# A change to a kernel

A Trainium2 kernel in raw Bass. Each change is traced through the code before it is run; then its result is given, and at the end why.

## The inputs

From the reference program:

~~~python
D_MODEL = 1024
BATCH = 1
SEQ = 512
DEPTH = 1
ATTN_HEADS = 8
ATTN_HEAD_DIM = 64
ATTN_WIDTH = ATTN_HEADS * ATTN_HEAD_DIM
GMLP_GROUPS = 8
GMLP_GROUP_DIM = 64
GMLP_WIDTH = GMLP_GROUPS * GMLP_GROUP_DIM
MIX_WIDTH = ATTN_WIDTH + GMLP_WIDTH
IN_COLS = 3 * ATTN_WIDTH + 2 * GMLP_WIDTH
Q_BLOCK = 128
GMLP_CHUNK = 128
PEER_HEADS = 8
PEER_N_KEYS = 128
PEER_N_EXPERTS = PEER_N_KEYS * PEER_N_KEYS
PEER_QUERY_DIM = 256
PEER_HALF = PEER_QUERY_DIM // 2
PEER_TOPK = 16
PEER_TOKEN_BLOCK = 128
PLE_DIM = 256
LN_EPS = 1e-5
DEEPNORM_ALPHA = (2.0 * DEPTH) ** 0.25
DEEPNORM_BETA = (8.0 * DEPTH) ** -0.25
kernel_name = "hybrid_sb_attn_gmlp_peer_deepnorm"
_drawn_inputs = setup_inputs
def setup_inputs(seed: int = 0) -> dict:
    key = jax.random.key(seed)
    ks = jax.random.split(key, 24)
    f32 = jnp.float32
    n = lambda k, shape, s: jax.random.normal(k, shape, f32) * s
    L = DEPTH
    return {
        "x": n(ks[0], (BATCH, SEQ, D_MODEL), 1.0),
        "p": n(ks[1], (DEPTH, BATCH, SEQ, PLE_DIM), 1.0),
        "w_in": n(ks[2], (L, D_MODEL, IN_COLS), D_MODEL ** -0.5),
        "attn_out_g": 1.0 + n(ks[3], (L, ATTN_WIDTH), 0.05),
        "gmlp_vn_g": 1.0 + n(ks[4], (L, GMLP_WIDTH), 0.05),
        "gmlp_vn_b": n(ks[5], (L, GMLP_WIDTH), 0.02),
        "gmlp_ws": n(ks[6], (L, GMLP_GROUPS, GMLP_CHUNK, GMLP_CHUNK), GMLP_CHUNK ** -0.5),
        "gmlp_bs": 1.0 + n(ks[7], (L, GMLP_GROUPS, GMLP_CHUNK), 0.1),
        "gmlp_out_g": 1.0 + n(ks[8], (L, GMLP_WIDTH), 0.05),
        "w_out": n(ks[9], (L, MIX_WIDTH, D_MODEL), MIX_WIDTH ** -0.5 * DEEPNORM_BETA),
        "ln1_g": 1.0 + n(ks[10], (L, D_MODEL), 0.05),
        "ln1_b": n(ks[11], (L, D_MODEL), 0.02),
        "peer_wq": n(ks[12], (L, D_MODEL, PEER_HEADS * PEER_QUERY_DIM), D_MODEL ** -0.5),
        "peer_subkeys": n(ks[13], (L, PEER_HEADS, 2, PEER_N_KEYS, PEER_HALF), PEER_HALF ** -0.5),
        "peer_u": n(ks[14], (L, PEER_N_EXPERTS, D_MODEL), D_MODEL ** -0.5),
        "peer_v": n(ks[15], (L, PEER_N_EXPERTS, D_MODEL), DEEPNORM_BETA),
        "ln2_g": 1.0 + n(ks[16], (L, D_MODEL), 0.05),
        "ln2_b": n(ks[17], (L, D_MODEL), 0.02),
        "ple_wproj": n(ks[18], (L, PLE_DIM, D_MODEL), PLE_DIM ** -0.5 * DEEPNORM_BETA),
        "ple_wgate": n(ks[19], (L, D_MODEL, D_MODEL), D_MODEL ** -0.5),
        "ple_bgate": n(ks[20], (L, D_MODEL), 0.02),
        "ln3_g": 1.0 + n(ks[21], (L, D_MODEL), 0.05),
        "ln3_b": n(ks[22], (L, D_MODEL), 0.02),
    }
def setup_inputs(seed=0):
    import zlib
    import numpy as np
    out = dict(_drawn_inputs(seed))
    spreads = {}
    factors = {'gmlp_vn_b': 3.793, 'ln2_b': 2.969, 'ple_bgate': 29.207, 'ln3_b': 2.835}
    for name, (base, spread) in spreads.items():
        noise = np.random.default_rng([zlib.crc32(name.encode()), seed]).standard_normal(out[name].shape)
        drawn = base * np.exp(spread * noise) if base else spread * noise
        out[name] = __import__('jax').numpy.asarray(drawn.astype(out[name].dtype))
    for name, factor in factors.items():
        out[name] = (out[name] * factor).astype(out[name].dtype)
    return out
~~~

## The kernel

This version passes the check below. Parts that the changes do not touch are left out, as marked.

~~~python
import math
from contextlib import ExitStack
import numpy as np
import concourse.bass as bass
from concourse import mybir
FP32 = mybir.dt.float32
U32 = mybir.dt.uint32
I32 = mybir.dt.int32
ALU = mybir.AluOpType
ACT = mybir.ActivationFunctionType
AX = mybir.AxisListType
P = 128
D = 1024
S = 512
NT = S // P
KD = D // P
AH, DH = 8, 64
AW = AH * DH
G = 8
WB = AW // P
PH, TOPK, NKEY = 8, 16, 128
QD = 256
# ... lines 23 to 32 left out
HALF = D // 2
REST = S - P
# ... lines 35 to 44 stand in the diff
for _u in range(NU):
    RUN.append(0 if _u == 0 else RUN[-1] + (UNITS[_u][0] != UNITS[_u - 1][0]))
NR = RUN[-1] + 1
# ... lines 48 to 70 stand in the diff
           (19, 20), (21, 22), (23, 24), (25, 27), (28, 29), (30, 32), (33, 35))
NP = len(PIECES)
# ... lines 73 to 77 left out
BATCHES = ([(0, range(8)), (1, range(4)), (1, range(4, 8))]
# ... lines 79 to 85 left out
OUT_PARTS = {
    1: dict(p1=1, p2=3, p3=6, p4=7, rms=1, a1=4, a2=5,
            s0=8, a3=9, a4=9, s1=9, mv=11, n0=13, n1=14),
    2: dict(p1=1, p2=2, p3=3, p4=10, rms=1, a1=4, a2=6,
            s0=7, a3=7, a4=14, s1=14, mv=14, n0=15, n1=19),
# ... lines 91 to 97 stand in the diff
    return 5 if m == 0 else 2
def av_bank(m):
    return 1 if m == 0 else 4
def piece_of(t, i):
    return NP + 7 * (t - 1) + i
# ... lines 103 to 106 left out
        self.sem, self.n = sem, 0
# ... lines 108 to 110 left out
def build(nc, a, out):
    ctx = ExitStack()
    with ctx:
        def sb(name, shape, dt=FP32):
            return ctx.enter_context(nc.sbuf_tensor(name, shape, dt))
        def sem(name):
            return ctx.enter_context(nc.semaphore(name))
        ident = sb("ident", [P, P])
        neg_tri = sb("neg_tri", [P, P])
        neg_one = sb("neg_one", [P, P])
        neg_mask = sb("neg_mask", [P, P])
# ... lines 122 to 124 left out
        arena = sb("arena", [P, 50688])
# ... lines 126 to 144 left out
        qs = sb("qs", [P, QD])
# ... lines 146 to 164 left out
        at = [0]
        def take(n):
            at[0] += n
            return arena[:, at[0] - n:at[0]]
        ring = take(RING * 2 * D)
        w_k, w_q, w_v, w_gu = take(4096), take(4096), take(4096), take(4096)
        w_late = arena[:, at[0] - 8192:at[0]]
        subk = take(PH * 2 * NKEY)
# ... lines 173 to 179 stand in the diff
        gv_flat = take(3 * AW)
        vn_g, vn_b = take(AW), take(AW)
        ln1_g, ln1_b = take(D), take(D)
        rows = ring.rearrange("p (r n) -> p r n", r=RING)
        late_sum = rows[:, LATE % RING, PART:2 * D]
# ... lines 185 to 200 left out
        fix0T = cands[0:2, 0:P]
        pre_rows = cands[0:2, P:3 * P]
# ... lines 203 to 209 stand in the diff
        w_outG = w_gu.rearrange("p (c n) -> p c n", c=WB)
        kT = kT_flat.rearrange("p (b s) -> p b s", b=WB)
        v_tok = v_flat.rearrange("p (t c) -> p t c", t=NT)
        wsT = v_flat[:, AW:AW + G * P].rearrange("p (g t) -> p g t", g=G)
        bs_b = v_flat[:, AW + G * P:].rearrange("p (b t) -> p b t", b=WB)
        xT_0 = x1T_0.rearrange("p (k n) -> p k n", k=KD)
# ... lines 216 to 239 stand in the diff
        psf = ps[:, :, :].rearrange("p b n -> p (b n)")
        def pair(b):
            return psf[:, b * 512:b * 512 + D]
# ... lines 243 to 261 left out
        subk0_in = sem("subk0_in")
        wout0_in = [sem(f"wout0_in{i}") for i in range(5)]
# ... lines 264 to 270 stand in the diff
        l_masked = sem("l_masked")
        a_masked = sem("a_masked")
# ... lines 273 to 282 left out
        z_done = sem("z_done")
# ... lines 284 to 287 left out
        av_done = sem("av_done")
        attn_sq = sem("attn_sq")
        attn_kept = sem("attn_kept")
        gm_ready = sem("gm_ready")
        gm_sq = sem("gm_sq")
# ... lines 293 to 305 left out
        x_scaled = sem("x_scaled")
# ... lines 307 to 318 left out
        piece_done = sem("piece_done")
# ... lines 320 to 322 left out
        q_done = sem("q_done")
        qs_ready = sem("qs_ready")
        score_done = sem("score_done")
        score_used = sem("score_used")
# ... lines 327 to 339 left out
        run_added = sem("run_added")
# ... lines 341 to 343 left out
        cols_kept = sem("cols_kept")
        sums_done = sem("sums_done")
# ... lines 346 to 348 left out
        mean_spread = sem("mean_spread")
        bias_spread = sem("bias_spread")
# ... lines 351 to 356 stand in the diff
        embedding_done = sem("embedding_done")
        gate_ready = sem("gate_ready")
# ... lines 359 to 365 left out
        def _(sp):
# ... lines 367 to 371 left out
            def load_gv():
                sp.dma_start(ring[:, 12288:12288 + AW * GV_RING], a["w_gv"][:, 0:AW * GV_RING]).then_inc(wgv_in[0], 16)
# ... lines 374 to 388 left out
            sp.dma_start(rows0[0:KD, :], a["ln1_g"][0, :].rearrange("(k n) -> k n", k=KD)).then_inc(small_in, 16)
            sp.dma_start(rows0[KD:2 * KD, :], a["ln1_b"][0, :].rearrange("(k n) -> k n", k=KD)).then_inc(small_in, 16)
            sp.dma_start(rows0[2 * KD:, :], a["gmlp_bs"][0]).then_inc(small_in, 16)
            sp.dma_start(wsT, a["wsT"][:, :, :]).then_inc(ws_in, 16)
            sp.dma_start(vn_g, a["gmlp_vn_g"][0, :].partition_broadcast(P)).then_inc(vn_in, 16)
            sp.dma_start(vn_b, a["gmlp_vn_b"][0, :].partition_broadcast(P)).then_inc(vn_in, 16)
            for j in range(2):
                part = slice(j * 2048, (j + 1) * 2048)
                sp.dma_start(w_v[:, part], a["w_v"][:, part]).then_inc(wv_in[j], 16)
# ... lines 398 to 404 stand in the diff
            sp.dma_start(ln1_g, a["ln1_g"][0, :].partition_broadcast(P)).then_inc(ln1_in, 16)
            sp.dma_start(ln1_b, a["ln1_b"][0, :].partition_broadcast(P)).then_inc(ln1_in, 16)
            sp.dma_start(xT, a["xT"][:, :, P:S]).then_inc(xT_in, 16)
            sp.dma_start(subk[:, 2 * NKEY:], a["subk"][:, 2 * NKEY:]).then_inc(subk_in, 16)
            for half in range(2):
                sp.dma_start(bs_b[half * DH:(half + 1) * DH, :, :],
                             a["gmlp_bs"][0].rearrange("(b h) t -> h b t", h=2)[half]
# ... lines 412 to 429 stand in the diff
                    sp.dma_start(out[0, t * P:(t + 1) * P, j * HALF:(j + 1) * HALF],
                                 x2[t][:, j * HALF:(j + 1) * HALF]).then_inc(out_done, 16)
            for u in range(1, 6):
                load_wq(u)
            sp.wait_ge(piece_done, 13)
            sp.dma_start(w_outG, a["w_out"][:, 4:8, :]).then_inc(wout_in[1], 16)
# ... lines 436 to 453 stand in the diff
                store(TAILS[i], i)
            sp.wait_ge(out_done, 2 * 16 * NT)
        @block.gpsimd
        def _(pool):
            nc.gpsimd.memset(ident[:, :], 0.0).then_inc(const_ready, 1)
            nc.gpsimd.memset(neg_tri[:, :], -1.0).then_inc(const_ready, 1)
            nc.gpsimd.memset(neg_one[:, :], -1.0).then_inc(const_ready, 1)
            nc.gpsimd.memset(neg_mask[:, :], MASKED).then_inc(const_ready, 1)
# ... lines 462 to 507 left out
        def _(pe):
            mm = nc.tensor.matmul
# ... lines 510 to 641 left out
            def sum_squares(bank, squares, c):
                for b in range(WB):
                    i = mm(ps[:, bank, c:c + 1], squares[:, b, :], ones[:, :], start=(b == 0), stop=(b == WB - 1))
                return i
# ... lines 646 to 659 left out
            def x_transposes(t, j):
                if j == 0:
                    pe.wait_ge(attn_kept, X_AFTER[t] + 1)
                else:
                    pe.wait_ge(x_scaled, 2 * t)
# ... lines 665 to 679 stand in the diff
                               x1T[t][:, k, :], start=(k == 0), stop=(k == KD - 1))
# ... lines 681 to 689 stand in the diff
            for _ in range(2):
                mm(blocks(7), neg_one[:, :], neg_one[:, :].unsqueeze(1).to_broadcast([P, WB, P]), start=True, stop=True,
                   skip_group_check=True)
            pe.wait_ge(const_ready, 9)
            for j in range(2):
                pe.wait_ge(x0_in[j], 16)
                transposes(5 + j, x1_0, j).then_inc(x0_tr, 1)
# ... lines 697 to 701 left out
            project_0(0, w_k, wk_in, KD // 2, KD).then_inc(proj_done, 1)
            project_0(1, w_q, wqp_in, 0, KD).then_inc(proj_done, 1)
# ... lines 704 to 743 left out
            for c in range(WB):
                if c != 1:
                    pe.wait_ge(wout0_in[(2, 2, 3, 4)[c]], 16)
                for j in range(2):
                    i = mm(ps[:, 5 + j, :], gmT[0][:, c, :], w_out0[:, 4 + c, j * HALF:(j + 1) * HALF],
                           start=False, stop=(c == WB - 1), skip_group_check=True)
                    if c == WB - 1:
                        i.then_inc(out0_done, 1)
# ... lines 752 to 758 stand in the diff
                    for k in range(4 * j, 4 * j + 4):
                        if half == 0:
                            pe.wait_ge(pre_kept, k + 1)
                        i = mm(ps[:, 5 + half, 0:P + 2], wq[0][k][:, half * P:(half + 1) * P], pre_T[:, k, :],
                               start=(k == 0), stop=(k == KD - 1), skip_group_check=True)
                    if j == 1:
                        i.then_inc(query0_done if half == 0 else q_done, 1)
# ... lines 766 to 776 left out
            for half in range(2):
                pe.wait_ge(pre_rows_kept, half + 1)
                mm(ps[:, half, 0:NKEY], fix0T, pre_rows[:, half * NKEY:(half + 1) * NKEY], start=False, stop=True,
                   skip_group_check=True).then_inc(half0_done if half == 0 else score_done, 1)
# ... lines 781 to 787 left out
            for j in range(2):
                pe.wait_ge(x1_ready, j + 1)
                transposes(5 + j, x1_0, j).then_inc(x1T0_tr, 1)
            project_gv(2, x_cols(1), GV_RING, KD).then_inc(proj_done, 1)
            def piece_half(p, half):
# ... lines 793 to 802 left out
                if half == 1:
                    i.then_inc(piece_done, 1)
            def out_piece(t, i):
                p = piece_of(t, i)
                bank = piece_bank(p)
                wait_taken(p - 2)
                if i == 0:
# ... lines 810 to 816 stand in the diff
                        pe.wait_ge(wout_in[1], 16)
                    project_half(bank, gmT[t], w_outG, i // 2).then_inc(piece_done, 1)
                elif i in (2, 4):
# ... lines 820 to 822 left out
                    project_half(bank, attnT[t], w_outA, i // 2 - 1).then_inc(piece_done, 1)
# ... lines 824 to 846 stand in the diff
                if k0 == KD - 2:
                    mm(ps[0:2, 4 + j, :], iota16[0:1, 0:2], b_gate[0:1, j * HALF:(j + 1) * HALF],
                       start=False, stop=True, skip_group_check=True).then_inc(sums_done, 1)
            def y_transposes(i):
                t = TAILS[i]
                if i == 0:
# ... lines 853 to 858 stand in the diff
            def gate_product(i, c0, c1, k0, k1, bank, place=0):
                t = TAILS[i]
# ... lines 861 to 865 left out
                if k1 == KD:
                    m.then_inc(gate_done, 1)
            def spread_mean():
                pe.wait_ge(sums_kept, 1)
                pe.wait_ge(picks_ready, 2)
                for j in range(2):
                    k = mm(ps[:, 4 + j, :], picks[:, 0, :], sum_rows[:, j * HALF:(j + 1) * HALF], start=True, stop=True)
                k.then_inc(mean_spread, 1)
# ... lines 874 to 886 stand in the diff
                    for half in range(2):
                        if step == HALF_AT[p][half]:
                            piece_half(p, half)
                for t in range(1, NT):
# ... lines 891 to 900 left out
                for t in range(1, NT):
# ... lines 902 to 908 left out
                            out_piece(t, i)
# ... lines 910 to 918 stand in the diff
                    if step == SUMS_AT + k:
                        weight_sums(k // 4, k % 4 * 2)
                if step == SPREAD_SUMS_AT:
# ... lines 922 to 945 left out
            def combine(u, c):
                r = RUN[u]
                first = c == 0 and (u == 0 or RUN[u - 1] != r)
                last = c == TOPK - 1 and u == RUN_END[r]
# ... lines 950 to 966 left out
            for u in range(NU):
                for c in range(TOPK):
                    combine(u, c)
                    if u == 0 and c == 0:
                        query(1)
                    if u == 0 and c == 1:
                        pe.wait_ge(subk_in, 16)
                        key_scores(1)
# ... lines 975 to 982 stand in the diff
                        background(u * NG + c // 2)
            last = NT - 1
            quarters = [(c * QD, (c + 1) * QD, (6, 7, run_bank(NR - 1), run_bank(NR - 1) + 1)[c]) for c in range(4)]
            pe.wait_ge(ple_used, 2 * last)
            pe.wait_ge(score_used, NU)
            pe.wait_ge(run_added, NR + 1)
            for c, (c0, c1, bank) in enumerate(quarters):
                if c == 1:
                    transposes(4, acc[last], 0).then_inc(y_tr, 1)
                    pe.wait_ge(late_added, TOPK - LATE)
                    transposes(5, late_sum, 0).then_inc(last_summed, 1)
                if c == 2:
                    pe.wait_ge(run_added, NR + 2)
                    transposes(5, acc[last], 1).then_inc(y_tr, 1)
# ... lines 997 to 1000 left out
        def _(act):
            fn = nc.scalar.activation
# ... lines 1003 to 1010 left out
            def log_terms(m):
# ... lines 1012 to 1015 left out
                fn(e[:, :, 0:w], e[:, :, 0:w], ACT.Exp, scale=-1.0).then_inc(act_at, 1)
                act.wait_ge(act_at, 2 * m + 2)
                fn(e[:, :, 0:w], e[:, :, 0:w], ACT.Ln, bias=1.0).then_inc(log_ready, 1)
            def exp_args(m):
# ... lines 1020 to 1023 left out
                fn(e[:, :, 0:w], ps[:, z_bank(m):z_bank(m) + 2, 0:w], ACT.Exp).then_inc(a_ready, 1)
            def square_attn(m):
# ... lines 1026 to 1028 left out
                act.wait_ge(av_done, m + 1)
                if m in (3, 7):
                    act.wait_ge(piece_done, piece_of(t - 1, 0) + 1)
                fn(asq[:, p0:p0 + np_, :], blocks(av_bank(m))[:, 0:np_, :], ACT.Square).then_inc(attn_sq, 1)
            def square_gm(t):
# ... lines 1034 to 1040 stand in the diff
            def scale_x(t, j):
                act.wait_ge(x_tr, 2 * (t - 1) + j + 1)
                fn(x1[t][:, 4 * j:4 * j + 4, :], blocks(4), ACT.Copy, scale=ALPHA).then_inc(x_scaled, 1)
            def keep_gv(t):
# ... lines 1045 to 1053 stand in the diff
                fn(expv[:, i, :], best[:, i, :], ACT.Exp, bias=negmax[:, i:i + 1],
                   accum_out=esum[:, i:i + 1]).then_inc(exp_ready, 1)
            def keep_x1T(t, j):
                dst = x1T[t][:, 4 * j:4 * j + 4, :]
                if t == 0:
                    act.wait_ge(x1T0_tr, j + 1)
                    fn(dst, blocks(5 + j), ACT.Copy).then_inc(x1T_ready, 1)
                else:
                    p = piece_of(t, 5 + j)
                    act.wait_ge(piece_done, p + 1)
                    if t == 1 and j == 0:
                        act.wait_ge(gm_ready, NT)
                    fn(dst, blocks(piece_bank(p)), ACT.Copy).then_inc(piece_taken[p % 2], 1)
            act.preload_act_table_set("natural_log_exp_and_others")
            act.wait_ge(x0_tr, 1)
            fn(xT_0[:, 0:WB, :], blocks(5), ACT.Copy).then_inc(xT0_kept[0], 1)
            act.wait_ge(proj_done, 2)
            fn(q_tok0, ps[:, 1, :], ACT.Copy, scale=QSCALE).then_inc(q0_tok, 1)
            act.wait_ge(q0_tr, 1)
            fn(q_0, blocks(4), ACT.Copy).then_inc(q0_kept, 1)
# ... lines 1074 to 1088 left out
            for k in range(KD):
                act.wait_ge(pre_tr, k // 4 + 1)
                fn(pre_T[:, k, 0:P], ps[:, (4, 7)[k // 4], k % 4 * P:(k % 4 + 1) * P], ACT.Copy,
                   scale=ln1_cols[:, k:k + 1]).then_inc(pre_kept, 1)
            for half in range(2):
                act.wait_ge(q_done if half else query0_done, 1)
                fn(pre_q[:, half, :], ps[:, 5 + half, 0:P + 2], ACT.Copy).then_inc(pre_q_kept, 1)
                if half == 0:
                    act.wait_ge(pre_rows_done, 1)
                    fn(pre_rows[:, 0:NKEY], ps[0:2, 2, 0:NKEY], ACT.Copy).then_inc(pre_rows_kept, 1)
            act.wait_ge(fix0_tr, 1)
            fn(fix0T, ps[0:2, 4, 0:P], ACT.Copy).then_inc(fix0_kept, 1)
            act.wait_ge(pre_rows_done, 2)
            fn(pre_rows[:, NKEY:2 * NKEY], ps[0:2, 2, NKEY:2 * NKEY], ACT.Copy).then_inc(pre_rows_kept, 1)
# ... lines 1103 to 1106 left out
            def keep_piece(p):
                kind, b = PIECES[p]
                act.wait_ge(piece_done, p + 1)
                src = ps[:, piece_bank(p), 0:REST].rearrange("p (t n) -> p t n", t=3)
                if kind == "q":
# ... lines 1112 to 1120 stand in the diff
            def keep_bias(j):
                act.wait_ge(bias_spread, j + 1)
                fn(gate_bias[:, j * HALF:(j + 1) * HALF], ps[:, 6, :], ACT.Copy).then_inc(bias_kept, 1)
            def keep_columns():
                act.wait_ge(cols_done, 1)
                fn(gcols[:, :, :], ps[:, 6, 0:2 * KD].rearrange("p (i k) -> p k i", i=2), ACT.Copy).then_inc(cols_kept, 1)
            def gate_sigmoid(i, n, c0, c1):
                act.wait_ge(gate_arg, 2 * i + n + 1)
                fn(gate[:, c0:c1], gate[:, c0:c1], ACT.Sigmoid).then_inc(gate_ready, 1)
            def activate(u, g):
# ... lines 1131 to 1136 left out
                fn(gel[:, i, cols], hid[:, i, cols], ACT.Gelu).then_inc(gel_ready, 1)
# ... lines 1138 to 1145 left out
                if ends:
                    c = cols.stop
                    act.wait_ge(dots_done, NU * TOPK)
                    fn(gel[:, i, c:c + 1], hid[:, i, c:c + 1], ACT.Gelu).then_inc(gel_ready, 1)
                    act.wait_ge(gel_ready, NU * NG + 1)
                    fn(actv[:, i, c:c + 1], gel[:, i, c:c + 1], ACT.Copy, scale=gates[:, i, c:c + 1])\
                        .then_inc(actv_ready, 1)
            def background(step):
# ... lines 1154 to 1165 left out
                        if step == out_step(t, f"n{j}") + 2:
                            keep_x1T(t, j)
# ... lines 1168 to 1176 stand in the diff
                    keep_sums()
                for j in range(2):
                    if step == SPREAD_SUMS_AT + 3 + 4 * j:
                        keep_bias(j)
                for i in range(NT - 1):
# ... lines 1182 to 1198 left out
            for u in range(NU):
                for g in range(NG):
                    activate(u, g)
                    if u == 0 and g < NT - 1:
# ... lines 1203 to 1210 stand in the diff
                act.wait_ge(last_var, i + 1)
                fn(rtmp[:, 0:1], var_e[:, 0:1], ACT.Sqrt).then_inc(last_root, 1)
# ... lines 1213 to 1217 left out
        def _(dve):
# ... lines 1219 to 1510 left out
            def add_run(r):
                t = RUN_TILE[r]
                dve.wait_ge(slot_free, (RUN_END[r] + 1) * TOPK)
                if RUN_TILE.index(t) == r:
                    v.scalar_tensor_tensor(out=acc[t], in0=x1T_flat[t], scalar=ALPHA, in1=pair(run_bank(r)),
                                           op0=ALU.mult, op1=ALU.add).then_inc(run_added, 1)
                else:
                    v.tensor_tensor(acc[t], pair(run_bank(r)), acc[t], ALU.add).then_inc(run_added, 1)
            def add_half(j, bank):
                half = acc[NT - 1][:, j * HALF:(j + 1) * HALF]
                v.tensor_tensor(half, ps[:, bank, :], half, ALU.add).then_inc(run_added, 1)
            def add_late(c):
# ... lines 1523 to 1525 left out
                dve.wait_ge(actv_ready, (NU - 1) * TOPK + c + 1)
                if c == LATE:
                    v.tensor_scalar(r, r, weight, None, ALU.mult).then_inc(late_added, 1)
                else:
                    dve.wait_ge(late_added, c - LATE)
                    v.scalar_tensor_tensor(out=late_sum, in0=r, scalar=weight, in1=late_sum, op0=ALU.mult, op1=ALU.add)\
# ... lines 1532 to 1538 stand in the diff
            def pick_rows():
                for i, factor in enumerate((1.0 / D, -1.0)):
                    v.tensor_scalar(picks[:, i, :], neg_one[0:2, :], ident[0:2, i:i + 1], factor, ALU.mult, ALU.mult)\
# ... lines 1542 to 1547 left out
            def gate_args(i, n, c0, c1, bank):
                dve.wait_ge(gate_done, 2 * i + n + 1)
                v.scalar_tensor_tensor(out=gate[:, c0:c1], in0=ps[:, bank, 0:c1 - c0], scalar=rstd[:, 0:1],
                                       in1=gate_bias[:, c0:c1], op0=ALU.mult, op1=ALU.add).then_inc(gate_arg, 1)
# ... lines 1552 to 1559 left out
            def add_embedding(i, n, c0, c1, bank, place, chunk):
                part = gate[:, c0:c1]
                dst = x2[TAILS[i]][:, c0:c1]
# ... lines 1563 to 1571 left out
            def background(at_step):
# ... lines 1573 to 1617 left out
                for i in range(NT - 1):
# ... lines 1619 to 1627 left out
                    if at_step == b + GATE_ARG:
                        gate_args(i, 0, 0, HALF, 6)
                        gate_args(i, 1, HALF, D, 4)
                    if at_step == b + ADD_0:
                        add_embedding(i, 0, 0, HALF, 5, 0, 0)
                    if at_step == b + ADD_1:
                        add_embedding(i, 1, HALF, D, 6, 0, 1)
# ... lines 1635 to 1640 stand in the diff
                for g in range(NG):
                    if u == 1 and g == 0:
                        norm_gates(1)
# ... lines 1644 to 1650 stand in the diff
                        if g in (first, first + 1):
# ... lines 1652 to 1660 left out
                    if u == NU - 1 and g == 6:
                        dve.wait_ge(slot_free, (NU - 1) * TOPK + LATE)
                        add_half(1, run_bank(NR - 1) + 1)
                    background(u * NG + g)
            last = NT - 1
            free = 2 - run_bank(NR - 1)
            c, i = TOPK - 1, (NU - 1) % 4
            dve.wait_ge(gel_ready, NU * NG + 1)
# ... lines 1669 to 1734 left out
~~~

## The check

Each version is built for the chip and then run in the instruction-level simulator with its race detector on. The run must end, and the outputs must be finite and agree with the reference within bounds. A version can fail by a data race, a semaphore race, a deadlock, NaN or inf, wrong values, a read of memory that it has not written, or a refusal by the build. The simulator fills memory that was never written with NaN and refuses most reads of bytes that still belong to an earlier tile.

## Change 1, to the kernel above

~~~diff
--- before.py
+++ after.py
@@ -35,10 +35,11 @@
 LATE = TOPK - 5
 GV_RING = 5
 PART = D + HALF
-UNITS = ([(0, h, 0) for h in range(PH)]
-         + [(1, 7, 0), (1, 6, 0), (1, 5, 0), (1, 4, 0), (2, 4, 0), (2, 3, 0), (1, 3, 0), (1, 2, 0)]
-         + [(2, 2, 0), (3, 2, 0), (3, 1, 0), (2, 1, 0), (1, 1, 0), (1, 0, 0), (2, 0, 0), (3, 0, 0)]
-         + [(3, 7, 0), (2, 7, 0), (2, 5, 0), (2, 6, 1), (3, 5, 0), (3, 6, 1), (3, 4, 0), (3, 3, 1)])
+A, G_, H, K, V = range(5)
+UNITS = ([(0, h, A) for h in range(PH - 1)] + [(0, 7, G_)]
+         + [(1, 7, G_), (1, 6, A), (1, 5, A), (1, 4, H), (2, 4, H), (2, 5, A), (2, 7, G_), (1, 3, K)]
+         + [(1, 2, V), (3, 3, K), (3, 4, H), (3, 5, A), (1, 0, H), (1, 1, A), (2, 1, A), (2, 0, H)]
+         + [(2, 3, K), (2, 2, V), (2, 6, A), (3, 2, V), (3, 6, A), (3, 7, G_), (3, 0, H), (3, 1, A)])
 NU = len(UNITS)
 assert sorted((t, h) for t, h, _ in UNITS) == [(t, h) for t in range(NT) for h in range(PH)]
 RUN = []
@@ -48,23 +49,28 @@
 RUN_TILE = [UNITS[RUN.index(r)][0] for r in range(NR)]
 RUN_END = [NU - 1 - RUN[::-1].index(r) for r in range(NR)]
 TAILS = (0, 1, 2, 3)
-TAIL_AT = {0: 155, 1: 187, 2: 227}
+TAIL_AT = {0: 155, 1: 187, 2: 219}
 Y_STATS, GATE_1, EMBED_0, GATE_ARG, Y_RESCALE = 2, 8, 11, 12, 10
 Y_VAR = {0: 3, 1: 4, 2: 3}
 ADD_0, EMBED_1, ADD_1 = 18, 17, 20
 LAST_VAR = {0: 26, 1: 26, 2: 22}
-assert RUN_END[NR - 1 - RUN_TILE[::-1].index(1)] == 21 and RUN_END[NR - 1 - RUN_TILE[::-1].index(2)] == 27
+assert RUN_END[NR - 1 - RUN_TILE[::-1].index(1)] == 21 and RUN_END[NR - 1 - RUN_TILE[::-1].index(2)] == 26
 def run_bank(r):
     return 2 if r >= 3 and r % 2 else 0
+EARLY = {24: (15, 6), 29: (16, 6), 23: (18, 4), 30: (19, 4), 31: (20, 6)}
+QUERIES = sorted(range(1, NU), key=lambda u: EARLY.get(u, (u - 2, 10)))
+Q_NO = {u: i + 1 for i, u in enumerate(QUERIES)}
+def kept_early(u, c):
+    return [v for v in EARLY if EARLY[v] == (u, c)]
 def wq_load(u):
-    n, held = 0, None
-    fresh = False
-    for t, h, b in UNITS[:u + 1]:
-        fresh = False
-        if b == UNITS[u][2]:
-            if h != held:
-                n, held, fresh = n + 1, h, True
-    return fresh, n
+    n, held, last, before, fresh = 0, None, None, None, False
+    for v in [0] + QUERIES[:Q_NO[u]]:
+        if UNITS[v][2] == UNITS[u][2]:
+            fresh = UNITS[v][1] != held
+            if fresh:
+                n, held, before = n + 1, UNITS[v][1], last
+            last = v
+    return fresh, n, before
 PIECES = (("k", 0), ("k", 1), ("q", 0), ("q", 1), ("k", 2), ("v", 1), ("k", 3), ("q", 2), ("q", 3),
           ("gu", 0), ("gu", 1), ("gu", 2), ("gu", 3), ("v", 2), ("v", 3))
 HALF_AT = ((2, 3), (4, 5), (6, 7), (8, 9), (10, 11), (12, 13), (14, 15), (16, 17),
@@ -91,7 +97,8 @@
     3: dict(p1=2, p2=5, p3=6, p4=7, rms=5, a1=6, a2=7,
             s0=8, a3=9, a4=9, s1=11, mv=12, n0=13, n1=19),
 }
-SPREAD_AT, COLUMNS_AT, PICK_AT, SUMS_AT, SPREAD_SUMS_AT, SCALE_AT = 120, 130, 131, 133, 143, 147
+COLUMNS_AT, PICK_AT, SUMS_AT, SPREAD_SUMS_AT, SCALE_AT = 130, 131, 133, 143, 147
+SPREAD_AT = (134, 136, 138, 140, 168, 170, 172, 174)
 def out_step(t, part):
     return OUT_AT[t] + OUT_PARTS[t][part]
 def z_bank(m):
@@ -173,7 +180,6 @@
         wq_a = take(KD * QD)
         x1_0 = take(D)
         x1T_0 = take(D)
-        wq_b = w_k.rearrange("p (i n) -> p i n", i=2)[:, :, 0:D]
         kT_flat = take(WB * S)
         v_flat = take(NT * AW)
         xT_flat = take(KD * REST)
@@ -203,7 +209,7 @@
         q_rest = w_k[:, 0:1536].rearrange("p (t b n) -> p t b n", t=3, b=WB)
         gu_rest = w_k[:, 1536:3072].rearrange("p (t b n) -> p t b n", t=3, b=WB)
         asq = w_k[:, 3072:3584].rearrange("p (b n) -> p b n", b=WB)
-        gsq = w_k[:, 3584:4096].rearrange("p (b n) -> p b n", b=WB)
+        gsq = [f.rearrange("p (b n) -> p b n", b=WB) for f in (w_k[:, 3584:4096], w_k[:, 3584:4096], w_q[:, 0:512])]
         e_buf = [w_q[:, 2048 * i:2048 * i + 1024].rearrange("p (i n) -> p i n", i=2) for i in range(2)]
         l_buf = [w_q[:, 2048 * i + 1024:2048 * i + 2048].rearrange("p (i n) -> p i n", i=2) for i in range(2)]
         w_outA = w_v.rearrange("p (c n) -> p c n", c=WB)
@@ -216,24 +222,27 @@
         xT = xT_flat.rearrange("p (k n) -> p k n", k=KD)
         gv = [gv_0] + [gv_flat[:, (t - 1) * AW:t * AW] for t in range(1, NT)]
         x1 = [x1_0.rearrange("p (k n) -> p k n", k=KD)] + [xT[:, :, (t - 1) * P:t * P] for t in range(1, NT)]
-        x1T_flat = [x1T_0, gv_flat[:, 0:D], arena[:, at[0] - 3 * D:at[0] - 2 * D], w_q[:, 0:D]]
+        x1T_flat = [x1T_0, gv_flat[:, 0:D], w_k[:, 0:D], w_q[:, 0:D]]
         x1T = [f.rearrange("p (k n) -> p k n", k=KD) for f in x1T_flat]
-        acc = [x1_0, w_k[:, 0:D], w_k[:, D:2 * D], w_k[:, 3 * D:4 * D]]
+        acc = [x1_0, w_q[:, D:2 * D], w_q[:, 3 * D:4 * D], w_k[:, 3 * D:4 * D]]
         x2 = x1T_flat
         gate_bias = ln1_g
         picks = ln1_g[0:2, D - 2 * P:D].rearrange("p (i n) -> p i n", i=2)
         gain_rows = ln1_g[0:2 * KD, 0:P]
         w_gate = w_late.rearrange("p (k n) -> p k n", k=KD)
-        w_proj = w_q[:, D:3 * D].rearrange("p (k n) -> p k n", k=2)
-        gate = w_q[:, 3 * D:4 * D]
+        w_proj = (w_q[:, 2 * D:3 * D], w_k[:, D:2 * D])
+        gate = arena[:, at[0] - 3 * D:at[0] - 2 * D]
         sum_rows = gate[0:2, :]
         ln2_g, ln2_b = kT_flat[:, 0:D], kT_flat[:, D:2 * D]
-        ln3_g, ln3_b = v_flat[:, 0:D], v_flat[:, D:2 * D]
-        b_gate = w_k[:, 2 * D:3 * D]
+        ln3_g, ln3_b = w_k[:, 2 * D:3 * D], x1_0
+        b_gate = w_q[:, 2 * D:3 * D]
         pT = ln1_b.rearrange("p (k s) -> p k s", k=2)
         gains = (ln2_g, ln2_b, ln3_g, ln3_b)
-        wq = [[wq_a[:, k * QD:(k + 1) * QD] for k in range(KD)],
-              [wq_b[:, k // 4, k % 4 * QD:(k % 4 + 1) * QD] for k in range(KD)]]
+        wq_homes = [(wq_a,), (gate, gv_flat[:, D:D + AW], w_k[:, 1536:2048]),
+                    (x1T_0, w_k[:, 2048:2560], w_k[:, 3584:4096]), (kT_flat,), (v_flat,)]
+        wq = [[home[:, i:i + QD] for home in homes for i in range(0, home.shape[-1], QD)] for homes in wq_homes]
+        early_q = {29: gv_flat[:, D:D + QD], 23: subk[:, 4 * QD:5 * QD], 30: subk[:, 5 * QD:6 * QD],
+                   31: gv_flat[:, D + QD:D + 2 * QD]}
         attnT = [q_0] + [q_rest[:, t - 1, :, :] for t in range(1, NT)]
         gmT = [gmT_0] + [gu_rest[:, t - 1, :, :] for t in range(1, NT)]
         ps = ctx.enter_context(nc.psum_tensor("ps", [P, 8, 512], FP32))
@@ -264,7 +273,7 @@
         wout_in = [sem("wout_in0"), sem("wout_in1")]
         ln1_in = sem("ln1_in")
         subk_in = sem("subk_in")
-        wq_in = [sem("wq_in0"), sem("wq_in1")]
+        wq_in = [sem(f"wq_in{b}") for b in range(5)]
         tail_in = sem("tail_in")
         const_ready = sem("const_ready")
         ws_masked = sem("ws_masked")
@@ -351,6 +360,9 @@
         bias_kept = sem("bias_kept")
         gate_arg = sem("gate_arg")
         gain_in = sem("gain_in")
+        ln2_in = sem("ln2_in")
+        ln3_in = sem("ln3_in")
+        proj_in = sem("proj_in")
         gain_spread = sem("gain_spread")
         gain_kept = sem("gain_kept")
         gate_done = sem("gate_done")
@@ -398,7 +410,7 @@
             load_parts(w_gu, "w_gu", wgu_in)
             sp.dma_start(gA[:, :], a["gA"][:, :]).then_inc(gain_cols_in, 16)
             sp.dma_start(gG[:, :], a["gG"][:, :]).then_inc(gain_cols_in, 16)
-            sp.dma_start(wq_a.rearrange("p (k n) -> p k n", k=KD), a["wq"][0]).then_inc(wq_in[0], 16)
+            sp.dma_start(wq_a.rearrange("p (k n) -> p k n", k=KD), a["wq"][0]).then_inc(wq_in[A], 16)
             sp.dma_start(subk[:, 0:2 * NKEY], a["subk"][:, 0:2 * NKEY]).then_inc(subk0_in, 16)
             for i, (c0, c1) in enumerate(WOUT_PARTS):
                 sp.dma_start(w_out0[:, c0:c1, :], a["w_out"][:, c0:c1, :]).then_inc(wout0_in[i], 16)
@@ -412,18 +424,27 @@
                              .partition_broadcast(DH)).then_inc(bs_in, 16)
             def load_wq(u):
                 b = UNITS[u][2]
-                if not wq_load(u)[0]:
+                fresh, n, before = wq_load(u)
+                if not fresh:
                     return
-                before = [v for v in range(u) if UNITS[v][2] == b]
-                if before:
-                    sp.wait_ge(q_done, before[-1] + 1)
-                else:
-                    sp.wait_ge(gate_done, 2 * TAILS.index(1) + 2)
-                h = UNITS[u][1]
-                if b == 0:
-                    sp.dma_start(wq_a.rearrange("p (k n) -> p k n", k=KD), a["wq"][h]).then_inc(wq_in[b], 16)
-                else:
-                    sp.dma_start(wq_b, a["wq"][h].rearrange("p (i k) n -> p i (k n)", i=2)).then_inc(wq_in[b], 16)
+                if before is not None:
+                    sp.wait_ge(q_done, Q_NO[before] + 1 if before else 1)
+                elif b == G_:
+                    sp.wait_ge(gm_ready, NT)
+                    sp.wait_ge(piece_done, piece_of(1, 3) + 1)
+                elif b == H:
+                    sp.wait_ge(run_added, 1)
+                    sp.wait_ge(piece_done, piece_of(2, 3) + 1)
+                elif b == K:
+                    sp.wait_ge(z_done, len(BATCHES))
+                elif b == V:
+                    sp.wait_ge(av_done, len(BATCHES))
+                c = 0
+                for home in wq_homes[b]:
+                    n = home.shape[-1]
+                    sp.dma_start(home, a["wq"][UNITS[u][1]].rearrange("p k n -> p (k n)")[:, c:c + n])\
+                        .then_inc(wq_in[b], 16)
+                    c += n
             def store(t, i):
                 for j in range(2):
                     sp.wait_ge(out_ready, 2 * i + j + 1)
@@ -436,18 +457,31 @@
             load_wq(6)
             sp.wait_ge(piece_done, NP)
             sp.dma_start(w_outA, a["w_out"][:, 0:4, :]).then_inc(wout_in[0], 16)
-            for u in range(7, 16):
+            for u in range(7, 17):
                 load_wq(u)
             for p in (piece_of(NT - 1, 5), piece_of(NT - 1, 6)):
                 sp.wait_ge(piece_taken[p % 2], p // 2 + 1)
-            for dst, name in zip(gains + (b_gate,), ("ln2_g", "ln2_b", "ln3_g", "ln3_b", "ple_bgate")):
-                sp.dma_start(dst[0:1, :], a[name][:, :]).then_inc(gain_in, 16)
+            sp.dma_start(b_gate[0:1, :], a["ple_bgate"][:, :]).then_inc(gain_in, 16)
             for i, name in enumerate(("ln2_g", "ln2_b")):
                 sp.dma_start(gain_rows[i * KD:(i + 1) * KD, :], a[name][0, :].rearrange("(k n) -> k n", k=KD))\
                     .then_inc(gain_in, 16)
-            for dst, src in ((w_gate, a["w_gate"][:, :, :]), (w_proj, a["w_proj"][:, :, :]), (pT, a["pT"][:, :, :])):
+            for dst, src in ((w_gate, a["w_gate"][:, :, :]), (pT, a["pT"][:, :, :])):
                 sp.dma_start(dst, src).then_inc(tail_in, 16)
-            for u in range(16, NU):
+            sp.wait_ge(q_done, Q_NO[24] + 1)
+            for dst, name in ((ln2_g, "ln2_g"), (ln2_b, "ln2_b")):
+                sp.dma_start(dst[0:1, :], a[name][:, :]).then_inc(ln2_in, 16)
+            for u in range(17, 21):
+                load_wq(u)
+            sp.wait_ge(sums_done, 2)
+            sp.wait_ge(q_done, Q_NO[29] + 1)
+            for k in range(2):
+                sp.dma_start(w_proj[k], a["w_proj"][:, k, :]).then_inc(proj_in, 16)
+            load_wq(21)
+            sp.wait_ge(q_done, Q_NO[30] + 1)
+            sp.wait_ge(gate_done, 2)
+            for dst, name in ((ln3_g, "ln3_g"), (ln3_b, "ln3_b")):
+                sp.dma_start(dst[0:1, :], a[name][:, :]).then_inc(ln3_in, 16)
+            for u in QUERIES[Q_NO[21]:]:
                 load_wq(u)
             sp.wait_ge(late_in[TOPK - LATE - 1], 16)
             for i in range(NT):
@@ -665,15 +699,15 @@
                 block_transposes(4, x1[t], j).then_inc(x_tr, 1)
             def query(u):
                 t, h, b = UNITS[u]
-                pe.wait_ge(wq_in[b], 16 * wq_load(u)[1])
-                pe.wait_ge(score_used, u)
+                pe.wait_ge(wq_in[b], 16 * len(wq_homes[b]) * wq_load(u)[1])
+                pe.wait_ge(score_used, EARLY[u][0] + 2 if u in EARLY else u)
                 if t == 0:
                     pe.wait_ge(x1T_ready, 2)
                 else:
                     wait_taken(piece_of(t, 5))
                     wait_taken(piece_of(t, 6))
                 if u > 1:
-                    pe.wait_ge(qs_ready, u - 1)
+                    pe.wait_ge(qs_ready, Q_NO[u] - 1)
                 for half in range(2):
                     for k in range(KD):
                         i = mm(ps[:, 7, half * P:(half + 1) * P], wq[b][k][:, half * P:(half + 1) * P],
@@ -681,9 +715,13 @@
                 i.then_inc(q_done, 1)
             def key_scores(u):
                 h = UNITS[u][1]
-                pe.wait_ge(qs_ready, u)
+                pe.wait_ge(qs_ready, Q_NO[u])
+                if u in EARLY:
+                    pe.wait_ge(score_used, u)
+                kept = early_q.get(u, qs)
+                q = (neg_tri[:, :], neg_mask[:, :]) if u == 24 else (kept[:, 0:P], kept[:, P:QD])
                 for half in range(2):
-                    i = mm(ps[:, 7, QD + half * P:QD + (half + 1) * P], qs[:, half * P:(half + 1) * P],
+                    i = mm(ps[:, 7, QD + half * P:QD + (half + 1) * P], q[half],
                            subk[:, (h * 2 + half) * NKEY:(h * 2 + half + 1) * NKEY], start=True, stop=True)
                 i.then_inc(score_done, 1)
             pe.wait_ge(const_ready, 3)
@@ -752,7 +790,7 @@
             for j in range(2):
                 pe.wait_ge(pre_ready, j + 1)
                 transposes((4, 7)[j], x1_0, j).then_inc(pre_tr, 1)
-            pe.wait_ge(wq_in[0], 16)
+            pe.wait_ge(wq_in[A], 16)
             pe.wait_ge(pre_cols_ready, 1)
             for j in range(2):
                 for half in range(2):
@@ -810,7 +848,7 @@
                     pe.wait_ge(attn_sq, TILE_LAST[t] + 1)
                     sum_squares(bank, asq, 0)
                     pe.wait_ge(gm_sq, t + 1)
-                    sum_squares(bank, gsq, 1).then_inc(piece_done, 1)
+                    sum_squares(bank, gsq[t - 1], 1).then_inc(piece_done, 1)
                 elif i in (1, 3):
                     if i == 1:
                         pe.wait_ge(gm_kept, t + 1)
@@ -824,23 +862,25 @@
                 else:
                     pe.wait_ge(x1_ready, 2 * t + i - 4)
                     block_transposes(bank, x1[t], i - 5).then_inc(piece_done, 1)
-            def spread_gain(i):
-                if i == 0:
-                    pe.wait_ge(gain_in, 16 * (len(gains) + 3))
-                    pe.wait_ge(x_scaled, 2 * NT - 1)
+            def spread_gain(n):
+                if n == 0:
+                    pe.wait_ge(ln2_in, 16 * 2)
+                    pe.wait_ge(cols_kept, 1)
+                elif n == 4:
+                    pe.wait_ge(ln3_in, 16 * 2)
+                    pe.wait_ge(gate_arg, 2)
                 else:
-                    pe.wait_ge(gain_kept, i)
-                for j in range(2):
-                    k = mm(ps[:, 4 + j, :], neg_one[0:1, :], gains[i][0:1, j * HALF:(j + 1) * HALF],
-                           start=True, stop=True)
-                k.then_inc(gain_spread, 1)
+                    pe.wait_ge(gain_kept, n)
+                mm(ps[:, 6 if n < 4 else 4, :], neg_one[0:1, :], gains[n // 2][0:1, n % 2 * HALF:(n % 2 + 1) * HALF],
+                   start=True, stop=True).then_inc(gain_spread, 1)
             def gain_columns():
-                pe.wait_ge(gain_kept, len(gains))
+                pe.wait_ge(gain_in, 16 * 3)
                 nc.tensor.transpose(ps[:, 6, 0:2 * KD], gain_rows, ident[0:2 * KD, 0:2 * KD]).then_inc(cols_done, 1)
             def weight_sums(j, k0):
                 if k0 == 0 and j == 0:
-                    pe.wait_ge(tail_in, 16 * 3)
+                    pe.wait_ge(tail_in, 16 * 2)
                     pe.wait_ge(cols_kept, 1)
+                    pe.wait_ge(x_scaled, 2 * NT - 1)
                 for k in range(k0, k0 + 2):
                     mm(ps[0:2, 4 + j, :], gcols[:, k, :], w_gate[:, k, j * HALF:(j + 1) * HALF],
                        start=(k == 0), stop=False, skip_group_check=True)
@@ -853,6 +893,7 @@
                     pe.wait_ge(gate_scaled, KD)
                 else:
                     pe.wait_ge(ple_used, 2 * i)
+                    pe.wait_ge(gain_kept, 2 * len(gains))
                 pe.wait_ge(run_added, NR - RUN_TILE[::-1].index(t))
                 for j in range(2):
                     transposes(4 + j, acc[t], j).then_inc(y_tr, 1)
@@ -874,13 +915,17 @@
             def spread_bias(j):
                 if j:
                     pe.wait_ge(bias_kept, 1)
+                else:
+                    pe.wait_ge(gain_kept, 4)
                 mm(ps[:, 6, :], picks[:, 1, :], sum_rows[:, j * HALF:(j + 1) * HALF], start=True, stop=True)\
                     .then_inc(bias_spread, 1)
             def embedding_product(i, j, bank):
                 t = TAILS[i]
+                if i == 0 and j == 0:
+                    pe.wait_ge(proj_in, 16 * 2)
                 for k in range(2):
                     m = mm(ps[:, bank, :], pT[:, k, t * P:(t + 1) * P],
-                           w_proj[:, k, j * HALF:(j + 1) * HALF], start=(k == 0), stop=(k == 1))
+                           w_proj[k][:, j * HALF:(j + 1) * HALF], start=(k == 0), stop=(k == 1))
                 m.then_inc(embedding_done, 1)
             def background(step):
                 for p in range(NP):
@@ -910,9 +955,8 @@
                     for j in range(2):
                         if step == out_step(t, f"n{j}"):
                             out_piece(t, 5 + j)
-                for i in range(len(gains)):
-                    if step == SPREAD_AT + 2 * i:
-                        spread_gain(i)
+                if step in SPREAD_AT:
+                    spread_gain(SPREAD_AT.index(step))
                 if step == COLUMNS_AT:
                     gain_columns()
                 for k in range(KD):
@@ -975,8 +1019,10 @@
                     if u == 0 and c in (1, 3):
                         t = 2 + c // 2
                         project_gv(1 + t, x_cols(t), GV_RING, KD).then_inc(proj_done, 1)
-                    if c == 10 and u + 2 < NU:
+                    if c == 10 and u + 2 < NU and u + 2 not in EARLY:
                         query(u + 2)
+                    for e in kept_early(u, c):
+                        query(e)
                     if c == 12 and u + 2 < NU:
                         key_scores(u + 2)
                     if c % 2:
@@ -1034,7 +1080,7 @@
                 act.wait_ge(gm_ready, t + 1)
                 if t >= 2:
                     act.wait_ge(piece_done, piece_of(t - 1, 0) + 1)
-                fn(gsq, gmT[t], ACT.Square).then_inc(gm_sq, 1)
+                fn(gsq[t - 1], gmT[t], ACT.Square).then_inc(gm_sq, 1)
             def scale_x0():
                 act.wait_ge(x0_tr, 2)
                 fn(x1_0, x1_0, ACT.Copy, scale=ALPHA).then_inc(x_scaled, 1)
@@ -1045,9 +1091,15 @@
                 act.wait_ge(proj_done, 3 if t == 0 else 5 + t)
                 fn(gv[t], ps[:, 2 if t == 0 else 1 + t, :], ACT.Gelu).then_inc(gv_kept, 1)
             def keep_query(u):
-                act.wait_ge(q_done, u + 1)
-                act.wait_ge(score_done, u)
-                fn(qs[:, :], ps[:, 7, 0:QD], ACT.Copy).then_inc(qs_ready, 1)
+                act.wait_ge(q_done, Q_NO[u] + 1)
+                if u not in EARLY:
+                    act.wait_ge(score_done, u)
+                    fn(qs[:, :], ps[:, 7, 0:QD], ACT.Copy).then_inc(qs_ready, 1)
+                elif u == 24:
+                    fn(neg_tri[:, :], ps[:, 7, 0:P], ACT.Copy)
+                    fn(neg_mask[:, :], ps[:, 7, P:QD], ACT.Copy).then_inc(qs_ready, 1)
+                else:
+                    fn(early_q[u], ps[:, 7, 0:QD], ACT.Copy).then_inc(qs_ready, 1)
             def gate_exp(u):
                 i = u % 4
                 act.wait_ge(ids_ready, u + 3)
@@ -1112,9 +1164,10 @@
                     fn(q_rest[:, :, b, :], src, ACT.Copy, scale=QSCALE).then_inc(piece_taken[p % 2], 1)
                 else:
                     fn(gu_rest[:, :, b, :], src, ACT.Gelu).then_inc(piece_taken[p % 2], 1)
-            def keep_gain(i):
-                act.wait_ge(gain_spread, i + 1)
-                fn(gains[i], pair(4), ACT.Copy, scale=-1.0).then_inc(gain_kept, 1)
+            def keep_gain(n):
+                act.wait_ge(gain_spread, n + 1)
+                fn(gains[n // 2][:, n % 2 * HALF:(n % 2 + 1) * HALF], ps[:, 6 if n < 4 else 4, :], ACT.Copy, scale=-1.0)\
+                    .then_inc(gain_kept, 1)
             def keep_sums():
                 act.wait_ge(sums_done, 2)
                 fn(sum_rows, pair(4)[0:2, :], ACT.Copy).then_inc(sums_kept, 1)
@@ -1168,9 +1221,8 @@
                 for m in range(1, len(BATCHES)):
                     if step == Z_AT[m] + TO_ABS:
                         sizes(m)
-                for i in range(len(gains)):
-                    if step == SPREAD_AT + 2 + 2 * i:
-                        keep_gain(i)
+                if step - 1 in SPREAD_AT:
+                    keep_gain(SPREAD_AT.index(step - 1))
                 if step == COLUMNS_AT + 2:
                     keep_columns()
                 if step == SUMS_AT + KD + 1:
@@ -1203,8 +1255,10 @@
                         keep_gv(g + 1)
                     if u == 0 and g == 0:
                         keep_query(1)
-                    if g == 6 and u + 2 < NU:
+                    if g == 6 and u + 2 < NU and u + 2 not in EARLY:
                         keep_query(u + 2)
+                    for e in kept_early(u, 2 * g - 2):
+                        keep_query(e)
                     background(u * NG + g)
             for i in range(2):
                 act.preload_act_table_set("sqrt_and_others")
@@ -1532,7 +1586,7 @@
                         .then_inc(late_added, 1)
             def y_stats(i):
                 if i == 0:
-                    dve.wait_ge(gain_kept, len(gains))
+                    dve.wait_ge(gain_kept, 4)
                 for j in range(2):
                     dve.wait_ge(y_tr, 2 * i + j + 1)
                     half_stats(ps[:, 4 + j, :], j)
@@ -1635,6 +1689,8 @@
                     b += LAST_VAR[TAILS[i]]
                     if at_step == b:
                         mean_var()
+                    if at_step == b + 1 and i == 0:
+                        dve.wait_ge(gain_kept, 2 * len(gains))
                     if at_step in (b + 1, b + 2):
                         normed_half(x2[TAILS[i]], ln3_g, ln3_b, at_step - b - 1, out_ready)
             for u in range(NU):
@@ -1644,7 +1700,7 @@
                     dots(u, g)
                     if u == 0 and g == 0:
                         norm_gates(0)
-                    if u and RUN[u] != RUN[u - 1] and g == (0 if RUN[u] < 3 else 1 if RUN_END[RUN[u - 1]] in (21, 27) else 5):
+                    if u and RUN[u] != RUN[u - 1] and g == (0 if RUN[u] < 3 else 1 if RUN_END[RUN[u - 1]] in (21, 26) else 5):
                         add_run(RUN[u - 1])
                     if u + 1 < NU:
                         first = 0 if u else 2
~~~

### Trace

1. The hunks in order.
- UNITS: new head order, five weight homes A..V = 0..4. TAIL_AT[2] becomes 219. EARLY, QUERIES, Q_NO and kept_early are new, and wq_load follows query order.
- SPREAD_AT becomes eight steps. wq_b is removed.
- gsq becomes three views, the last at w_q[0:512].
- x1T_flat[2], acc[1], acc[2], w_proj, gate, ln3_g, ln3_b and b_gate move. wq_homes and early_q appear.
- Semaphores: wq_in gets five entries; ln2_in, ln3_in and proj_in are new.
- SP: load_wq, its calls, and the gain, projection and gate loads are reordered.
- PE: query, key_scores, gsq[t - 1], spread_gain by halves (banks 6 and 4), gain_columns, weight_sums, y_transposes, spread_bias, embedding_product and the early query calls.
- ACT: square_gm, keep_query, keep_gain and their schedule.
- DVE: waits on gain_kept, and the add_run case 26.

2. Unit table. 0..6 are (0,h,A) and 7 is (0,7,G_). Then 8 (1,7,G_), 9 (1,6,A), 10 (1,5,A), 11 (1,4,H), 12 (2,4,H), 13 (2,5,A), 14 (2,7,G_), 15 (1,3,K), 16 (1,2,V), 17 (3,3,K), 18 (3,4,H), 19 (3,5,A), 20 (1,0,H), 21 (1,1,A), 22 (2,1,A), 23 (2,0,H), 24 (2,3,K), 25 (2,2,V), 26 (2,6,A), 27 (3,2,V), 28 (3,6,A), 29 (3,7,G_), 30 (3,0,H), 31 (3,1,A). That is 32 distinct pairs, so the sorted assert holds. Tile 1's last run ends at unit 21. Tile 2 covers 22..26, so its last run ends at 26. Both run-end asserts hold.

3. Query order. An ordinary key is (u-2, 10). The early keys are 24 (15,6), 29 (16,6), 23 (18,4), 30 (19,4), 31 (20,6). Sorted, this gives 1..16, 24, 17, 29, 18, 19, 23, 20, 30, 21, 31, 22, 25, 26, 27, 28. Hence Q_NO is 16 for unit 16, 17 for 24, 18 for 17, 19 for 29, 20 for 18, 21 for 19, 22 for 23, 23 for 20, 24 for 30, 25 for 21, 26 for 31, 27 for 22, and 31 for 28. Query 0 supplies the first q_done, so `Q_NO[u] + 1` is the count after query u. PE issues `kept_early` queries at those (u, c) points, and ordinary ones at c == 10. The order agrees with the list.

4. Does ACT keep in the same order? `kept_early(u, 2 * g - 2)` with c 4 or 6 gives g 3 or 4. Ordinary keeps happen at g == 6. The sequence is the same, and `act.wait_ge(q_done, Q_NO[u] + 1)` matches it. qs_ready then counts to Q_NO[u], as key_scores requires.

5. PSUM bank 7 beside an early query. For 24 the PE waits for `score_used` 17, so the scores of unit 16 are already consumed. key_scores(17) comes later in the PE queue. For 29 the wait is 18, also after the last issued scores. `key_scores` adds `score_used, u` for early units. No overlap of a bank 7 write with a score read appears.

6. Where do early queries rest? 29 and 31 use gv_flat at D, inside home G_. The last G_ user is query 29 itself, and keep_query(29) waits for its q_done. 23 goes to subk columns 1024..1279, which is head 4. The last head 4 scoring is key_scores(18) at (16,12), before query 23 in PE order. 30 goes to head 5, last scored for 19 at (17,12). PE completes matmuls in program order, as the Trainium skill's TensorE page states, so q_done covers those reads.

7. First loads of the homes. G_ covers gate (the bytes of vn_g and vn_b), gv[3] and gmT[1]. It waits on `gm_ready, NT` and `piece_of(1, 3)`. H covers x1T_0, gmT[2] and the old gsq, and waits on `run_added` 1 and `piece_of(2, 3)`. K waits for all z batches and V for all av batches. Each home's DMAs share one semaphore, but the query waits for the full sum 16 * len(homes) * n, so no partial count passes as a landing.

8. Are the fresh loads all called? wq_load applied per home, in query order:
- A: 0..6 are heads 0..6. 9 reuses 6. 10 is fresh (head 5, n = 8). 13 and 19 reuse it. 21 is fresh (head 1, n = 9). 31 and 22 reuse it. 26 is fresh (n = 10), and 28 reuses it.
- G_: 7 is fresh; 8, 14 and 29 reuse it.
- K: 15 is fresh; 24 and 17 reuse it.
- V: 16 is fresh; 25 and 27 reuse it.
- H: 11 is fresh (head 4, n = 1). 12 and 18 reuse it. 23 is fresh (head 0, n = 2, before = 18). 20 and 30 reuse it.

So one load must come from `load_wq(23)`.

9. The SP calls: `range(1, 6)`, 6, `range(7, 17)`, `range(17, 21)`, 21, then `QUERIES[Q_NO[21]:]`. The last is QUERIES[25:] = 31, 22, 25, 26, 27, 28. Unit 23 sits at index 21, so it is in neither range nor slice. Could `load_wq(20)` perform it instead? wq_load(20) walks [0] plus the first 23 queries, ending ..., 23, 20. At 23, held becomes 0 and fresh is True. At 20, `fresh = UNITS[v][1] != held` is 0 != 0, False. Then `if not fresh: return`. load_wq(30) is not called either, and would also return. Head 0 is never loaded into home H.

10. The waiting side. query(23) executes `pe.wait_ge(wq_in[b], 16 * len(wq_homes[b]) * wq_load(u)[1])`, which is 16 * 3 * 2 = 96. The only increments of wq_in[H] are the three DMAs of load_wq(11), totalling 48. The SP text that calls load_wq is printed whole from the ln2 loads onward. The earlier printed loops name 1..16, of which only 11 is fresh in H. PE therefore stops at unit 18, c = 4 for ever.

11. What follows from the stop? SP's later `sp.wait_ge(q_done, Q_NO[30] + 1)` needs 25 and can reach only 22. ACT's keep of 23 waits for q_done 23. DVE starves of later scores and sums. Nothing else increments wq_in[H].

12. Remaining places. gsq[2] at w_q[0:512] shares bytes with e_buf[0], and acc[1] and acc[2] share bytes with l_buf. The batch placement is left out, so the final ordering of those accesses cannot be read; no unordered pair is shown. For w_proj, SP waits for `sums_done, 2` and for query 29. b_gate's reader precedes the sums increment in PE order. ln3_b in x1_0, the bytes of acc[0], is loaded after `gate_done, 2`, by which point the tile 0 transposes have been read. These show no fault.

13. Weighing. The missing second load of home H is certain on every schedule and stops PE at query(23). A race in the reused w_q bytes is only possible, and would rest on unseen lines. The forecast is a hang: PE waits for 96 on a semaphore that ends at 48.

Verdict before the run: it deadlocks (chance of passing: 3 in 100).

### Result

The version failed with a data race.

~~~text
RaceCondition: Single-core race (core 0)
READ(arena) without proper synchronization with prior op WRITE(arena) that updates ln2_in to 16, but this READ only waited on ln2_in >= 0. The prior op is SDMA packets on HWDGE queue of SP (qSPDynamicHW) engines 0 (#59 on engine 0).
Prior Instruction I-129 :  SP DMACopy wait:S[q_done]>=18 out=[dt.float32@arena_set+38912:[[50688, 1], [1, 1024]]] in=[dt.float32@in_ln2_g_set:[[1024, 1], [1, 1024]]] queue=qSPDynamicHW mode=Copy oob_is_err=True cce_op=AluOpType.bypass single_packet=False ant_dge_precooked=True  update:S[ln2_in]+=16
Current Instruction I-5822 :  PE Matmult wait:S[qs_ready]>=17 out=[dt.float32@ps_set+3584:[[4096, 128], [1, 128]]] in=[dt.float32@arena_set+20480:[[50688, 128], [1, 128]], dt.float32@arena_set+38912:[[50688, 128], [1, 128]]] start_tensor_calc=True stop_tensor_calc=False tile_size=(128, 128) tile_position=(0, 0) 
~~~

## Trying a fix

The DMA of ln2_g into arena columns 38912 to 39935 waits for `q_done` 18. The PE Matmult reads column 38912 and writes column 0 of bank 7. Its wait for `qs_ready` 17 is `Q_NO[u] - 1` for unit 17, whose head lies in home K, `kT_flat`. Home K's queries run 15, 24, 17, so `q_done` reaches 18 after query 24 and 19 only after query 17. The added `sp.wait_ge(q_done, Q_NO[24] + 1)` takes the highest unit for the last reader. The SP must await query 17 before either ln2 row. The same slip, unit order for query order, sits in `range(17, 21)`: it omits unit 23, the fresh load of home H found in steps 8 to 10. The waits on 29 and 30 name true last readers.

~~~diff
--- before.py
+++ after.py
@@ -468,8 +468,8 @@
             for dst, src in ((w_gate, a["w_gate"][:, :, :]), (pT, a["pT"][:, :, :])):
                 sp.dma_start(dst, src).then_inc(tail_in, 16)
-            sp.wait_ge(q_done, Q_NO[24] + 1)
+            sp.wait_ge(q_done, Q_NO[17] + 1)
             for dst, name in ((ln2_g, "ln2_g"), (ln2_b, "ln2_b")):
                 sp.dma_start(dst[0:1, :], a[name][:, :]).then_inc(ln2_in, 16)
-            for u in range(17, 21):
+            for u in QUERIES[Q_NO[24]:Q_NO[20]]:
                 load_wq(u)
             sp.wait_ge(sums_done, 2)
~~~

Count 19 follows query 17 at (15, 10), before `spread_gain(0)` at step 134 in unit 16, so no cycle arises. The new slice is 17, 29, 18, 19, 23, 20; only 23 is fresh. It waits for `q_done` 21 and lifts `wq_in[H]` to 96 before query 23 at (18, 4). Home H's bytes are free then: `acc[3]` is first written at unit 20. The remaining risk is the reused `w_q` bytes, whose ordering rests on left-out lines. Chance of passing: 83 in 100.

The patched version passed the check.

The run confirms the two patched hunks together; the hang over unit 23 was never run alone, so the second hunk is not proven by itself, and the patched version was not run on a chip. The patch cures the race by awaiting home K's last query, and supplies home H's missing load. It keeps the whole plan of the change and gives up only the chance to load the ln2 rows during query 17.

## Why change 1 failed

The rule that decides the case is in the code: a DMA into a reused home needs a wait that covers the home's last reader, and `QUERIES`, not the unit number, says which query reads it last. Before the change `kT_flat` was no weight home, so no query read the bytes of the ln2 rows.

The second fault has its own rule: a wait for a count needs every load that the count includes to be issued. `wq_load` counts along `QUERIES`, but the calls run in unit order up to 21 and only then along `QUERIES`. Unit 23 comes before 20 and 21 in the query order, so neither part calls it.

A chip would be harmed too: nothing orders the DMA with these matmuls, so partition 0 of the weights can hold `ln2_g` values (not run).

The trace in hindsight. Step 8 listed "24 and 17 reuse it" for home K, and step 3 put 17 after 24. No step set that against `sp.wait_ge(q_done, Q_NO[24] + 1)` and `ln2_g, ln2_b = kT_flat[:, 0:D], kT_flat[:, D:2 * D]`. Step 12 visited `w_proj`, `b_gate` and `ln3_b` but skipped the ln2 loads, then closed with "These show no fault". Comparing 18 with query 17's 19 would have shown the race.

Steps 9 and 10 stand on recount, so a hang in unit 18 is likely behind the race (not run alone).

Step 13 weighed the hang only against a race in the reused `w_q` bytes. The race that stopped the run comes in unit 15, ahead of the hang.

To carry over. When a change reorders the readers of a reused buffer, recompute which reader is last in issue order, and check every later write into those bytes, including DMAs through another name, against that reader's semaphore count. Check too that each fresh load in the new order is really called.
